# A change to a kernel

A Trainium2 kernel in Tile for eight cores. Each change is traced through the code before it is run; then its result is given, and at the end why.

## The inputs

From the reference program:

~~~python
D_MODEL = 1024
BATCH = 1
SEQ = 512
DEPTH = 2
CTX_LEN = 256
GRID_W = 64
HEAD_DIM = 64
GLA_HEADS = 4
GLA_DK = 32
GLA_DV = 64
GLA_RANK = 16
GLA_TAU = 16.0
GLA_CHUNK = 64
NAT_HEADS = 4
NAT_WIN_ROWS = 8
NAT_WIN_COLS = 16
SWA_Q_HEADS = 8
SWA_KV_HEADS = 2
SWA_WINDOW = 128
SWA_BLOCK = SWA_WINDOW
ROPE_BASE = 10000.0
N_EXPERTS = 16
EXPERT_FF = 1024
CAPACITY_FACTOR = 2
NORM_EPS = 1e-6
GLA_WIDTH = GLA_HEADS * GLA_DV
NAT_WIDTH = NAT_HEADS * HEAD_DIM
SWA_WIDTH = SWA_Q_HEADS * HEAD_DIM
MIX_WIDTH = GLA_WIDTH + NAT_WIDTH + SWA_WIDTH
KV_WIDTHS = (GLA_HEADS * GLA_DK, GLA_WIDTH, GLA_RANK, GLA_RANK, NAT_WIDTH, NAT_WIDTH, SWA_KV_HEADS * HEAD_DIM, SWA_KV_HEADS * HEAD_DIM)
Q_WIDTHS = (GLA_HEADS * GLA_DK, GLA_WIDTH, NAT_WIDTH, SWA_WIDTH)
KV_WIDTH = sum(KV_WIDTHS)
IN_WIDTH = KV_WIDTH + sum(Q_WIDTHS)
kernel_name = 'hybrid_dit_gla_natten_swa_ecmoe'
_drawn_inputs = setup_float32
def setup_float32(seed: int = 0) -> dict:
    key = jax.random.key(0)
    ks = jax.random.split(key, 18)
    def nrm(k, shape, scale):
        return jax.random.normal(k, shape, jnp.float32) * scale
    return {
        'x': nrm(ks[0], (BATCH, SEQ, D_MODEL), 1.0),
        'c': nrm(ks[1], (BATCH, D_MODEL), 1.0),
        'ctx': nrm(ks[2], (BATCH, CTX_LEN, D_MODEL), 1.0),
        'c_ctx': nrm(ks[3], (D_MODEL,), 1.0),
        'w_mod': nrm(ks[4], (DEPTH, D_MODEL, 6 * D_MODEL), 0.5 * D_MODEL ** -0.5),
        'b_mod': nrm(ks[5], (DEPTH, 6 * D_MODEL), 0.02),
        'norm_gains': 1.0 + nrm(ks[6], (DEPTH, 4, D_MODEL), 0.05),
        'w_in': nrm(ks[7], (DEPTH, D_MODEL, IN_WIDTH), D_MODEL ** -0.5),
        'w_out': nrm(ks[8], (DEPTH, MIX_WIDTH, D_MODEL), MIX_WIDTH ** -0.5),
        'gla_a_up': nrm(ks[9], (DEPTH, 2, GLA_RANK, GLA_HEADS * GLA_DK), GLA_RANK ** -0.5),
        'gla_a_bias': 1.0 + nrm(ks[10], (DEPTH, 2, GLA_HEADS * GLA_DK), 0.5),
        'gla_norm': 1.0 + nrm(ks[11], (DEPTH, GLA_DV), 0.05),
        'nat_rpb': nrm(ks[12], (DEPTH, NAT_HEADS, 2 * NAT_WIN_ROWS - 1, 2 * NAT_WIN_COLS - 1), 0.02),
        'swa_sink': nrm(ks[13], (DEPTH, SWA_Q_HEADS), 0.5),
        'w_router': nrm(ks[14], (DEPTH, D_MODEL, N_EXPERTS), D_MODEL ** -0.5),
        'w_gate': nrm(ks[15], (DEPTH, N_EXPERTS, D_MODEL, EXPERT_FF), D_MODEL ** -0.5),
        'w_up': nrm(ks[16], (DEPTH, N_EXPERTS, D_MODEL, EXPERT_FF), D_MODEL ** -0.5),
        'w_down': nrm(ks[17], (DEPTH, N_EXPERTS, EXPERT_FF, D_MODEL), EXPERT_FF ** -0.5),
    }
def setup_float32(seed=0):
    import zlib
    import numpy as np
    out = dict(_drawn_inputs(seed))
    spreads = {}
    factors = {'nat_rpb': 8.0, 'swa_sink': 8.0}
    for name, (base, spread) in spreads.items():
        noise = np.random.default_rng([zlib.crc32(name.encode()), seed]).standard_normal(out[name].shape)
        drawn = base * np.exp(spread * noise) if base else spread * noise
        out[name] = __import__('jax').numpy.asarray(drawn.astype(out[name].dtype))
    for name, factor in factors.items():
        out[name] = (out[name] * factor).astype(out[name].dtype)
    return out
def setup_inputs():
    return {k: jnp.asarray(v).astype(jnp.bfloat16) for k, v in setup_float32(0).items()}
~~~

## The kernel

This version passes the check below. Parts that the changes do not touch are left out, as marked.

~~~python
import numpy as np
import concourse.bass as bass
from concourse import mybir
F32 = mybir.dt.float32
F16 = mybir.dt.float16
BF = mybir.dt.bfloat16
ACT = mybir.ActivationFunctionType
ALU = mybir.AluOpType
AX = mybir.AxisListType
NEG = -30000.0
ALL = ("core_a", "core_b", "hbm")
GROUPS = [list(range(8))]
def input_shard_spec():
    return {
        "x": (None, ALL, None),
        "ctx": (None, ALL, None),
        "w_mod": (None, None, ALL),
        "b_mod": (None, ALL),
        "w_gate": (None, ALL, None, None),
        "w_up": (None, ALL, None, None),
        "w_down": (None, ALL, None, None),
    }
def _tables():
# ... lines 24 to 127 left out
    t["iota"] = np.tile(np.arange(64, dtype=np.float32), (128, 1))
# ... lines 129 to 142 left out
    def pack(parts, dt):
        n = sum(p.shape[-1] for p in parts)
        out = np.zeros((8, 128, n), dt)
        o = 0
        for p in parts:
            p = np.broadcast_to(p, (8,) + p.shape) if p.ndim == 2 else p
            out[:, :p.shape[1], o:o + p.shape[2]] = p
            o += p.shape[2]
        return out.reshape(1024, n)
    f32 = [("ident32", 0), ("cumf", 0), ("cumb", 0), ("rev", 0), ("slotm", 1), ("reset", 0), ("esel", 1), ("iota", 0), ("erow", 1)]
    f16 = [("gsel", 1), ("bsel", 1), ("ident16", 0), ("natsel", 1), ("rope", 1), ("swam", 1), ("glam", 0), ("rsum", 0)]
# ... lines 154 to 166 left out
    t["offs"] = offs
    return t
def kernel(tc, ins, outs):
    nc = tc.nc
    from contextlib import ExitStack
    with ExitStack() as st:
        _body(tc, nc, ins, outs, st)
def _body(tc, nc, ins, outs, st):
    V, S, PE, G = nc.vector, nc.scalar, nc.tensor, nc.gpsimd
# ... lines 176 to 184 left out
    T = _tables()
    offs = T["offs"]
    misc = px.tile([128, 512], F32, name="misc")
    turn = [0]
    def small():
        turn[0] = (turn[0] + 1) % 4
        return misc[:, 64 * turn[0]:64 * turn[0] + 64]
    def busy(n, on=None, bank=None, rows_=128, wts=None):
        for _ in range(n):
            gate(PE.matmul(misc[:] if bank is None else bank, lhsT=id16[:, 0:rows_] if wts is None else wts[:, 0:rows_], rhs=tab("swam") if wts is None else wts[:, 0:512], start=True, stop=True), on)
    def mm(shape, dt=F32, nm="mm"):
        return pm.tile(shape, dt, name=nm, tag="mm")
    def big(shape, dt=F32, nm="big"):
        return pb.tile(shape, dt, name=nm, tag="big")
    def gate(d, on):
        if on is not None:
            tc.add_manual_dep(d.ins, on.ins.name, mybir.DependencyInfo(mybir.DependencyClass.Sync, mybir.DependencyReason.DATA), reason="pace")
    gb = sp.tile([48, 2, 128], BF, name="gb")
    bb = sp.tile([7, 2, 128], BF, name="bb")
    rb = sp.tile([120, 4, 32], BF, name="rb")
# ... lines 205 to 207 left out
    cs = sp.tile([128, 2, 8], BF, name="cs")
# ... lines 209 to 211 left out
    def load_mod(l, on=None):
        wm = wp.tile([128, 8, 768], BF, name=f"wm{l}", tag="wd0")
        src = ins["w_mod"][l, :, :].rearrange("(p k) n -> p k n", p=128)
        for hh in range(0, 8, 2):
            gate(nc.sync.dma_start(out=wm[:, hh:hh + 2, :], in_=src[:, hh:hh + 2, :]), on)
        wms.append(wm)
# ... lines 218 to 222 left out
    x = sp.tile([96, 1024], F32, name="x")
    xb = sp.tile([96, 1024], BF, name="xb", tag="hx")
    tF16 = sp.tile([128, T["F16"].shape[1]], F16, name="tF16")
    tF32 = sp.tile([128, T["F32"].shape[1]], F32, name="tF32")
    tBF = sp.tile([128, T["BF"].shape[1]], BF, name="tBF")
    ts = sp.tile([24, 576], F16, name="ts")
    oh = sp.tile([128, 16, 64], F16, name="oh", tag="B8")
# ... lines 230 to 242 left out
    def tab(name, rows=128):
        o, w = offs[name]
        if name == "modsel":
            return ts[:]
        src = tF32 if name in ("ident32", "cumf", "cumb", "rev", "slotm", "reset", "esel", "iota", "erow") else tF16
        return src[0:rows, o:o + w]
    id16, id32 = tab("ident16"), tab("ident32")
    rope, swam = tab("rope", 64), tab("swam")
# ... lines 251 to 255 left out
    tiel, tiec = tBF[:, 0:560], tBF[:, 560:832]
    ones32 = sp.tile([128, 96], F32, name="ones32")
    G.memset(ones32[:], 1.0)
    eps = sp.tile([128, 1], F32, name="eps")
    V.memset(eps[:], 1e-6)
    V.tensor_copy(out=x[:], in_=xb[:])
    se = sp.tile([128, 16], F32, name="se")
    sT = sp.tile([128, 2, 8], F16, name="sT")
    csf = cs[:].rearrange("p j k -> p (j k)")
    S.activation(out=se[:], in_=csf, func=ACT.Exp, scale=-1.0)
    V.tensor_scalar(out=se[:], in0=se[:], scalar1=1.0, scalar2=None, op0=ALU.add)
    V.reciprocal(out=se[:], in_=se[:])
    V.tensor_tensor(out=sT[:].rearrange("p j k -> p (j k)"), in0=se[:], in1=csf, op=ALU.mult)
    MR = [sp.tile([24, 8, 128], F16, name=f"MR{l}") for l in range(2)]
    def make_mod(l):
        if l == 0:
            gp_, ps = mm([128, 12])[:], mm([128, 6, 2])[:]
        else:
            gp_, ps = misc[:, 256:268], misc[:, 272:284].rearrange("p (t j) -> p t j", j=2)
        PE.matmul(gp_, lhsT=gb[:, l, :], rhs=gsel, start=True, stop=True)
        mg = sp.tile([128, 12], F32, name="mg", tag="mg")
        V.tensor_copy(out=mg[:], in_=gp_)
        PE.matmul(ps.rearrange("p t j -> p (t j)"), lhsT=bb[:, l, :], rhs=bsel, start=True, stop=False)
        for k in range(8):
            for t in range(6):
                PE.matmul(ps[:, t, :], lhsT=wms[l][:, k, 128 * t:128 * t + 128], rhs=sT[:, :, k], start=False, stop=(k == 7 and t == 5))
        return ps, mg
    def share_mod(l, ps, mg):
        m32 = sp.tile([128, 12], F32, name="m32", tag="m32")
        mh = sp.tile([128, 24], F16, name="mh", tag="mh")
        V.tensor_tensor(out=m32[:], in0=ps.rearrange("p t j -> p (t j)"), in1=mg[:], op=ALU.mult)
        V.tensor_copy(out=mh[:, 0:12], in_=m32[:])
        V.tensor_tensor(out=mh[:, 12:24], in0=m32[:], in1=mh[:, 0:12], op=ALU.subtract)
        tp = mm([24, 128], F16)
        PE.transpose(tp[:], mh[:], id16)
        mrow = sp.tile([24, 128], F16, name=f"mrow{l}")
        mop = V.tensor_copy(out=mrow[:], in_=tp[:])
        with tc.collective(replica_groups=GROUPS, shared_outs=[MR[l][:]], sems=1) as cc:
            i1 = cc.remote_dma_broadcast_einops(MR[l][:], mrow[:], remote_sem=cc.sems[0], repeat="R p n -> S p R n")
            cc.wait_inc(cc.sems[0], i1, acquire=[MR[l][:]])
        return mop
    def one(shape=(128, 512)):
        return pb.tile(list(shape), F32, name="one", tag="big")
    W = {}
    def load_in(l, on=None, part=None):
        if part in (None, 0):
            W["in", l] = wp.tile([128, 8, 2336], BF, name=f"win{l}", tag="win")
        wi = W["in", l]
        src = ins["w_in"][l, :, :].rearrange("(k p) n -> p k n", p=128)
        for i, (c0, c1) in enumerate(((416, 800), (800, 1184), (0, 416), (1184, 1312), (1824, 2336), (1312, 1824))):
            if part is None or part == (0, 1, 2, 2, 2, 3)[i]:
                gate(nc.sync.dma_start(out=wi[:, :, c0:c1], in_=src[:, :, c0:c1]), on)
    def load_w(l, key, on=None, n=2):
        tg, nm, e = {"out": ("wd1", "w_out", None), "g0": ("wg0", "w_gate", 0), "u0": ("wu0", "w_up", 0), "d0": ("wd0", "w_down", 0),
                     "g1": ("win", "w_gate", 1), "u1": (None, "w_up", 1), "d1": ("wd1", "w_down", 1)}[key]
        if key == "g1":
            gu = wp.tile([128, 2, 8, 1024], BF, name=f"gu{l}", tag="win")
            W["g1", l] = gu[:, 0]
            W["u1", l] = gu[:, 1]
        elif key != "u1":
            W[key, l] = wp.tile([128, 8, 1024], BF, name=f"{key}_{l}", tag=tg)[:]
        w = W[key, l]
        src = (ins[nm][l, :, :] if e is None else ins[nm][l, e, :, :]).rearrange("(k p) n -> p k n", p=128)
        for k in range(0, 8, n):
            gate(nc.sync.dma_start(out=w[:, k:k + n, :], in_=src[:, k:k + n, :]), on)
    load_in(0, part=0)
    mrow_op = share_mod(0, *make_mod(0))
    load_in(0, mrow_op, part=1)
    nc.sync.dma_start(out=tF16[:, nE:], in_=dF16[bass.ds(spid * 128, 128), nE:])
    bias = sp.tile([128, 2, 2, 512], F16, name="bias")
    tp = mm([128, 64])
    PE.matmul(tp[:], lhsT=rb[:].rearrange("p g d -> p (g d)"), rhs=natsel, start=True, stop=True)
    rH = sp.tile([128, 2, 4, 8], F16, name="rH")
    V.tensor_copy(out=rH[:].rearrange("d h x r -> d x h r"), in_=tp[:].rearrange("d (x h r) -> d x h r", h=2, r=8))
    pss = [big([128, 2, 16, 32]) for _ in range(2)]
    for a in range(16):
        for hp in range(2):
            for b in range(4):
                PE.matmul(pss[b // 2][64 * hp:64 * hp + 64, b % 2, a, :], lhsT=oh[32 * b:32 * b + 32, a, :], rhs=rH[32 * b:32 * b + 32, hp, :, :], start=True, stop=True, tile_position=(32 * b, 64 * hp))
    bv = bias[:].rearrange("p l i (b r a) -> p b (l i) r a", b=4, r=8)
    for b in range(4):
        i_ = pss[b // 2][:, b % 2].rearrange("p a (x r) -> p x r a", r=8)
        if b % 2 == 0:
            V.tensor_copy(out=bv[:, b], in_=i_)
        else:
            S.activation(out=bv[:, b], in_=i_, func=ACT.Copy)
    qbd = sp.tile([128, 2, 2, 64], F16, name="qbd")
    G.memset(qbd[:], 0.0)
    qcbd = sp.tile([128, 2, 2, 32], F16, name="qcbd")
    G.memset(qcbd[:], 0.0)
    qsL = sp.tile([128, 2, 4, 64], F16, name="qsL")
    G.memset(qsL[:], 0.0)
    qcs = sp.tile([128, 2, 4, 32], F16, name="qcs")
    G.memset(qcs[:], 0.0)
    qb = sp.tile([128, 2, 4, 96], F32, name="qb")
    G.memset(qb[:], 0.0)
    qi = sp.tile([128, 2, 4, 96], F16, name="qi")
    G.memset(qi[:], 0.0)
    Pg = sp.tile([96, 2, 4, 96], F16, name="Pg")
    G.memset(Pg[:], 0.0)
    Wup = sp.tile([33, 2, 256], BF, name="Wup")
    G.memset(Wup[:], 0.0)
    gaT = sp.tile([33, 96], F16, name="gaT")
    G.memset(gaT[:], 1.0)
    ones = sp.tile([1, 128], F16, name="ones")
    G.memset(ones[:], 1.0)
    sinkc = sp.tile([128, 2, 4], F16, name="sinkc")
    sinkx = sp.tile([128, 2, 2], F16, name="sinkx")
    sinkr = sp.tile([1, 16], BF, name="sinkr")
    gng = sp.tile([96, 2, 64], BF, name="gng")
    wr = sp.tile([128, 2, 8, 16], BF, name="wr")
    def sink_setup():
        sps = mm([128, 2, 8])
        PE.matmul(sps[:].rearrange("p l h -> p (l h)"), lhsT=ones[:], rhs=sinkr[:], start=True, stop=True)
        for hp in range(2):
            V.tensor_copy(out=sinkc[64 * hp:64 * hp + 64], in_=sps[64 * hp:64 * hp + 64].rearrange("p l (i h) -> p l i h", h=2)[:, :, :, hp])
        for hp in range(4):
            V.tensor_copy(out=sinkx[32 * hp:32 * hp + 32], in_=sps[32 * hp:32 * hp + 32].rearrange("p l (g h) -> p l g h", h=4)[:, :, :, hp])
    def rstd_of(src, n, ncols, rows, tagp):
        r = rp.tile([rows, ncols], F32, name="rstd", tag="rstd" + tagp)
        S.activation(out=r[:], in_=src, func=ACT.Ln, scale=1.0 / n, bias=eps[0:rows, :])
        S.activation(out=r[:], in_=r[:], func=ACT.Exp, scale=-0.5)
        return r
    def sumsq(src, rows):
        junk = sp.tile([96, 1024], F16, name="junk", tag="junk")
        ss = rp.tile([96, 1], F32, name="ss", tag="ss")
        S.activation(out=junk[0:rows, :], in_=src, func=ACT.Square, accum_out=ss[0:rows, :])
        return ss
    def mod_rows(l, j, alloc=(mm, mm)):
        out = []
        for hf in range(2):
            ps = alloc[hf]([96, 512])
            for i in range(4 * hf, 4 * hf + 4):
                R_, t = divmod(8 * j + i, 6)
                last = PE.matmul(ps[:, 128 * (i - 4 * hf):128 * (i - 4 * hf) + 128], lhsT=modsel[:, t, :], rhs=MR[l][:, R_, :], start=True, stop=True)
            out.append(ps)
        return out, last
    def mods(l, ph):
        A, first = mod_rows(l, 3 * ph + 1)
        SH, _ = mod_rows(l, 3 * ph, (mm, one))
        return A, SH, first
    def mods_post(l, ph):
        GP = sp.tile([96, 1024], F16, name=f"GP{l}{ph}", tag="GP")
        ps, _ = mod_rows(l, 3 * ph + 2)
        for hf in range(2):
            S.activation(out=GP[:, 512 * hf:512 * hf + 512], in_=ps[hf][:], func=ACT.Copy)
        return GP
    HV = (slice(0, 512), slice(512, 1024))
    def rstd_bias(parts, rows, first):
        b = rp.tile([96, 1], F32, name="rb_", tag="rb_")
        V.tensor_scalar(out=b[0:rows], in0=parts[0:rows, first:first + 1], scalar1=1.0 / 1024, scalar2=1e-6, op0=ALU.mult, op1=ALU.add)
        return b
    qop = [None]
    def rstd2(parts, rows, b, second):
        q = rp.tile([96, 1], F32, name="rs_", tag="rs_")
        S.activation(out=q[0:rows], in_=parts[0:rows, second:second + 1], func=ACT.Ln, scale=1.0 / 1024, bias=b[0:rows])
        qop[0] = S.activation(out=q[0:rows], in_=q[0:rows], func=ACT.Exp, scale=-0.5)
        return q[0:rows]
    def sq_half(src, parts, hf, rows):
        junk = sp.tile([96, 512], F16, name="junk", tag="junk")
        return S.activation(out=junk[0:rows, :], in_=src, func=ACT.Square, accum_out=parts[0:rows, hf:hf + 1])
    def residual(ops, GP, rows, sw=1, out=None):
        parts = rp.tile([96, 2], F32, name="pa", tag="pa")
        t = sp.tile([96, 1024], F32, name="t", tag="t")
# ... lines 420 to 425 left out
        p2 = rp.tile([96, 2], F32, name="pa", tag="pa")
        for hf in range(2):
            d = V.scalar_tensor_tensor(out=(x if out is None else out)[0:rows, HV[hf]], in0=t[0:rows, HV[hf]], scalar=q, in1=x[0:rows, HV[hf]], op0=ALU.mult, op1=ALU.add)
        return p2, d
    def prenorm(A, SH, rows, out, parts):
        t = sp.tile([96, 1024], F32, name="t", tag="t")
        for hf in range(2):
            sq_half(x[0:rows, HV[hf]], parts, hf, rows)
            if hf == 1:
                b = rstd_bias(parts, rows, 0)
            V.tensor_tensor(out=t[0:rows, HV[hf]], in0=x[0:rows, HV[hf]], in1=A[hf][0:rows, :], op=ALU.mult)
        q = rstd2(parts, rows, b, 1)
        for hf in range(2):
            V.scalar_tensor_tensor(out=out[0:rows, HV[hf]], in0=t[0:rows, HV[hf]], scalar=q, in1=SH[hf][0:rows, :], op0=ALU.mult, op1=ALU.add)
        return q
    def make_router(l):
        at = mm([128, 2, 8, 2])
# ... lines 443 to 446 left out
        asb = sp.tile([128, 2, 8, 2], F32, name="asb", tag="asb")
        V.tensor_copy(out=asb[:], in_=at[:])
        WA = sp.tile([128, 2, 8, 2, 16], F32, name="WA", tag="WA")
        for i in range(2):
            for j in range(2):
                G.tensor_tensor(out=WA[:, i, :, j, :], in0=wr[:, l, :, :], in1=asb[:, i, :, j].unsqueeze(2).broadcast_to([128, 8, 16]), op=ALU.mult)
        return WA
    def router_cst(WA):
        cp = mm([96, 2, 16])
        for k in range(8):
            PE.matmul(cp[:], lhsT=ones32[:, 0:96], rhs=WA[:, 1, k, :, :], start=(k == 0), stop=(k == 7))
        cst = sp.tile([96, 16], F32, name="cst", tag="cst")
        V.tensor_copy(out=cst[0:64], in_=cp[0:64, 0, :])
        V.tensor_copy(out=cst[64:96], in_=cp[64:96, 1, :])
        return cst
    for l in range(2):
        two = l == 0
        rows = 96 if two else 64
        if l == 0:
# ... lines 466 to 468 left out
            for d in range(2):
                gate(nc.gpsimd.dma_start(out=Wup[16 * d:16 * d + 16, :, 128 * d:128 * d + 128], in_=ins["gla_a_up"][:, d, :, :].rearrange("l r n -> r l n")), mrow_op)
            gate(nc.gpsimd.dma_start(out=Wup[32:33, :, :], in_=ins["gla_a_bias"][:, :, :].rearrange("l d n -> l (d n)").unsqueeze(0)), mrow_op)
            gate(nc.gpsimd.dma_start(out=sinkr[:], in_=ins["swa_sink"][:, :].rearrange("l h -> (l h)").unsqueeze(0)), mrow_op)
            gate(nc.gpsimd.dma_start(out=gng[:], in_=ins["gla_norm"][:, :].unsqueeze(0).broadcast_to([96, 2, 64])), mrow_op)
        wi = W["in", l]
        h16 = sp.tile([96, 1024], F16, name="h16", tag="h16")
        if l == 0:
            parts = rp.tile([96, 2], F32, name="pa", tag="pa")
        prenorm(A, SH, 96, h16, parts)
        tp = mm([128, 8, 96], F16)
        hT = sp.tile([128, 8, 96], F16, name="hT", tag="hT")
# ... lines 481 to 488 left out
        def proj(c0, n):
            ps = mm([96, 512])
            for k in range(8):
                PE.matmul(ps[:, 0:n], lhsT=hT[:, k, :], rhs=wi[:, k, c0:c0 + n], start=(k == 0), stop=(k == 7))
            return ps
        k16 = sp.tile([96, 384], F16, name="k16", tag="k16")
        v16 = sp.tile([96, 384], F16, name="v16", tag="v16")
        q16 = sp.tile([96, 768], F16, name="q16", tag="h16")
        def do_rope(dst, ps, c0, nh):
            src = ps[0:64, c0:c0 + 64 * nh]
            tt = sp.tile([64, 2, 512], F16, name="tt", tag="t")
# ... lines 500 to 513 left out
        ps = proj(928, 256)
# ... lines 515 to 517 left out
        ps = proj(416, 512)
        V.tensor_copy(out=k16[:, 0:256], in_=ps[:, 0:256])
        S.activation(out=v16[:, 0:256], in_=ps[:, 256:512], func=ACT.Copy)
        ps = proj(0, 416)
        gk = sp.tile([96, 128], F32, name="gk", tag="gk")
        ga = sp.tile([96, 32], F32, name="ga", tag="ga")
        gv16 = sp.tile([96, 256], F16, name="gv16", tag="gv16")
        V.tensor_copy(out=gk[:], in_=ps[:, 0:128])
        V.tensor_copy(out=ga[:], in_=ps[:, 384:416])
        S.activation(out=gv16[:], in_=ps[:, 128:384], func=ACT.Copy)
        kT = sp.tile([128, 3, 96], F16, name="kT", tag="junk")
# ... lines 529 to 532 left out
        KT = sp.tile([128, 8, 288], F16, name="KT", tag="B9")
        VV = sp.tile([128, 6, 384], F16, name="VV", tag="C4")
        VL, VC = VV[:, 0:4, :], VV[:, 4:6, :]
# ... lines 536 to 549 left out
        V.tensor_copy(out=gaT[0:32, :], in_=tp[:])
# ... lines 551 to 553 left out
        la = sp.tile([96, 256], F32, name="la", tag="lA")
        lt = sp.tile([96, 256], F32, name="lt", tag="lt")
# ... lines 556 to 558 left out
        V.scalar_tensor_tensor(out=la[:], in0=zp, scalar=0.0, in1=lt[:], op0=ALU.min, op1=ALU.subtract)
        for d in range(2):
            PE.matmul(rps[:, 128 * d:128 * d + 128], lhsT=rev[:, 96 * d:96 * d + 96], rhs=la[:, 128 * d:128 * d + 128], start=True, stop=True)
        ekd = sp.tile([96, 2, 128], F32, name="ekd", tag="eg")
        S.activation(out=ekd[:].rearrange("p d k -> p (d k)"), in_=rps, func=ACT.Exp)
        kd = sp.tile([96, 2, 128], F16, name="kd", tag="kd")
        V.tensor_tensor(out=kd[:], in0=ekd[:], in1=gk[:].unsqueeze(1).broadcast_to([96, 2, 128]), op=ALU.mult)
# ... lines 566 to 569 left out
        E4 = sp.tile([128, 4, 2, 96], F32, name="E4", tag="mlo")
        e1, e2, e2p, e2m = (E4[:, i_] for i_ in range(4))
        S.activation(out=e1[:], in_=cps[:, :, 0:96], func=ACT.Exp)
        V.tensor_scalar(out=e2[:], in0=cps[:, :, 96:192], scalar1=-80.0, scalar2=80.0, op0=ALU.max, op1=ALU.min)
        S.activation(out=e2p[:], in_=e2[:], func=ACT.Exp)
        S.activation(out=e2m[:], in_=e2[:], func=ACT.Exp, scale=-1.0)
        smsg = sp.tile([128, 264], F16, name="smsg", tag="smsg")
# ... lines 577 to 580 left out
        V.tensor_copy(out=smsg[:, 0:256], in_=stp.rearrange("p s f -> p (s f)"))
        shi = smsg[:, 256:260].rearrange("p (d k) -> p d k", d=2)
        slo = smsg[:, 260:264].rearrange("p (d k) -> p d k", d=2)
        V.tensor_scalar(out=shi, in0=cps[:, :, 192:194], scalar1=NEG, scalar2=None, op0=ALU.max)
        V.scalar_tensor_tensor(out=slo, in0=cps[:, :, 192:194], scalar=NEG, in1=shi, op0=ALU.max, op1=ALU.subtract)
        GS = sp.tile([128, 8, 264], F16, name="GS", tag="B8")
# ... lines 587 to 592 left out
        ps = proj(1824, 512)
        qr = sp.tile([96, 512], F16, name="qr", tag="la")
# ... lines 595 to 600 left out
        ps = proj(1184, 128)
        gq = sp.tile([96, 128], F32, name="gq", tag="gq")
        V.tensor_scalar(out=gq[:], in0=ps[:, 0:128], scalar1=float(32 ** -0.5), scalar2=None, op0=ALU.mult)
# ... lines 604 to 611 left out
        gw = sp.tile([96, 256], F32, name="gw", tag="gw")
        pg = {}
        def p_nat():
            pg["n"] = proj(1568, 256)
        def p_natq():
            S.activation(out=q16[:, 0:256], in_=pg["n"][:, 0:256], func=ACT.Copy)
        def p_natT():
            tp = pg["t"] = mm([128, 2, 96], F16)
            for i in range(2):
                PE.transpose(tp[:, i, :], q16[:, 128 * i:128 * i + 128], id16[0:96, 0:96])
        def p_natc():
            tp = pg["t"]
            for hp in range(2):
                p_ = slice(64 * hp, 64 * hp + 64)
                V.tensor_scalar(out=qbd[p_, :, hp, :], in0=tp[p_, :, 0:64], scalar1=0.125, scalar2=None, op0=ALU.mult)
                if two:
                    V.tensor_scalar(out=qcbd[p_, :, hp, :], in0=tp[p_, :, 64:96], scalar1=0.125, scalar2=None, op0=ALU.mult)
        def p_gate(k0, k1):
            if k0 == 0:
                pg["g"] = mm([96, 512])
            for k in range(k0, k1):
                PE.matmul(pg["g"][:, 0:256], lhsT=hT[:, k, :], rhs=wi[:, k, 1312:1568], start=(k == 0), stop=(k == 7))
        def p_silu():
            ps = pg["g"]
            eg = sp.tile([96, 256], F32, name="eg", tag="eg")
            S.activation(out=eg[:], in_=ps[:, 0:256], func=ACT.Exp, scale=-1.0)
            S.activation(out=eg[:], in_=eg[:], func=ACT.Ln, bias=1.0)
            S.activation(out=eg[:], in_=eg[:], func=ACT.Exp, scale=-1.0)
            pg["e"] = eg
        def p_gw():
            V.tensor_tensor(out=gw[:], in0=pg["g"][:, 0:256], in1=pg["e"][:], op=ALU.mult)
            G.tensor_tensor(out=gw[:].rearrange("p (h d) -> p h d", h=4), in0=gw[:].rearrange("p (h d) -> p h d", h=4), in1=gng[:, l, :].unsqueeze(1).broadcast_to([96, 4, 64]), op=ALU.mult)
        kqT = sp.tile([128, 2, 96], F32, name="kqT", tag="kqT")
        ktl = sp.tile([128, 2, 96], F32, name="ktl", tag="ktl")
        gm = glam.rearrange("p (d h i) -> p d h i", d=2, h=4)
        def l_transpose():
            tp = mm([128, 2, 96])
            PE.transpose(tp[:, 0, :], gk[:], id32[0:96, 0:96])
            PE.transpose(tp[:, 1, :], gq[:], id32[0:96, 0:96])
            V.tensor_copy(out=kqT[:], in_=tp[:])
            V.tensor_tensor(out=ktl[:], in0=e2m[:], in1=kqT[:, 0:1, :].broadcast_to([128, 2, 96]), op=ALU.mult)
        def l_queries():
            for h in range(4):
                G.tensor_tensor(out=qb[32 * h:32 * h + 32, :, h, :], in0=e2p[32 * h:32 * h + 32, :, :], in1=kqT[32 * h:32 * h + 32, 1:2, :].broadcast_to([32, 2, 96]), op=ALU.mult)
            for h in range(4):
                G.tensor_tensor(out=qi[32 * h:32 * h + 32, :, h, :], in0=e1[32 * h:32 * h + 32, :, :], in1=kqT[32 * h:32 * h + 32, 1:2, :].broadcast_to([32, 2, 96]), op=ALU.mult)
        l_transpose()
        l_queries()
        WA = make_router(l)
        def l_scores(d):
            ps = mm([96, 4, 96])
            PE.matmul(ps[0:64, :, 0:64], lhsT=ktl[:, d, 0:64], rhs=qb[:, d, :, 0:64], start=True, stop=True)
            if two:
                PE.matmul(ps[64:96, :, 64:96], lhsT=ktl[:, d, 64:96], rhs=qb[:, d, :, 64:96], start=True, stop=True)
            V.tensor_tensor(out=Pg[0:64, d, :, 0:64], in0=ps[0:64, :, 0:64], in1=gm[0:64, d, :, :], op=ALU.mult)
            if two:
                V.tensor_tensor(out=Pg[64:96, d, :, 64:96], in0=ps[64:96, :, 64:96], in1=gm[64:96, d, :, 0:32], op=ALU.mult)
        mixT = sp.tile([128, 8, 96], F16, name="mixT", tag="hT")
        KTv = KT[:].rearrange("d r (i t) -> d r i t", i=3)
        def keys(i, p_, lat):
            return KTv[p_, :, i, 0:64 if lat else 96].rearrange("d r (b a) -> d b r a", a=16) if lat else KTv[p_, :, i, 64:96].rearrange("d r (b a) -> d b r a", a=16)
        every = slice(0, 128)
        tiles = [("s", 0), ("s", 1), ("s", 2), ("s", 3)] + [("cs", 0), ("cs", 1)] * two + [("n", 0), ("n", 1)] + [("cn", 0)] * two
        nt = len(tiles)
        D = [{} for _ in range(nt)]
        def t_score(j, n=0):
            kind, i = tiles[j]
            d = D[j]
            ps = d["ps"] = big([128, 1024])
            busy(n, bank=ps[:, 0:512])
            half = lambda g: slice(64 * g, 64 * g + 64)
            if kind == "s":
# ... lines 684 to 704 left out
        def t_max(j):
            d = D[j]
            d["nm"] = rp.tile([128, 1], F32, name="nm", tag="nm")
            V.tensor_reduce(out=d["nm"][:], in_=d["ps"][:, 0:d["n"]], axis=AX.X, op=ALU.max, negate=True)
        def t_exp(j):
            d = D[j]
            d["P"] = rp.tile([128, 769], F16, name="P", tag="P")
            d["sm"] = rp.tile([128, 1], F32, name="sm", tag="sm")
            S.activation(out=d["P"][:, 0:d["n"]], in_=d["ps"][:, 0:d["n"]], func=ACT.Exp, bias=d["nm"][:], scale=1.0, accum_out=d["sm"][:])
        def t_norm(j):
            d = D[j]
            sm, P = d["sm"], d["P"]
            V.reciprocal(out=sm[:], in_=sm[:])
            V.tensor_scalar(out=P[:, 0:d["nk"]], in0=P[:, 0:d["nk"]], scalar1=sm[:], scalar2=None, op0=ALU.mult)
        def t_transpose(j):
            d = D[j]
            d["tp"] = mm([128, 6, 128], F16)
            for b in range(d["nk"] // 128):
                PE.transpose(d["tp"][:, b, :], d["P"][:, 128 * b:128 * b + 128], id16)
        def t_copy(j):
            d = D[j]
            d["PT"] = rp.tile([128, 6, 128], F16, name="PT", tag="PT")
            nb = d["nk"] // 128
            S.activation(out=d["PT"][:, 0:nb].rearrange("p b q -> p (b q)"), in_=d["tp"][:, 0:nb].rearrange("p b q -> p (b q)"), func=ACT.Copy)
        def t_out(j):
# ... lines 730 to 732 left out
            PT = d["PT"]
# ... lines 734 to 745 left out
        def t_mix(j):
            kind, i = tiles[j]
            op = D[j]["op"]
            if kind in ("s", "n"):
                V.tensor_copy(out=mixT[:, (4 + i) if kind == "s" else (2 + i), 0:64], in_=op)
            else:
                t0 = 4 + 2 * i if kind == "cs" else 2
                V.tensor_copy(out=mixT[:, t0:t0 + 2, 64:96], in_=op.rearrange("p (i q) -> p i q", i=2))
        g = {}
        nk = 2 if two else 1
        def g_weights():
            S4 = sp.tile([128, 4, 8], F32, name="S4", tag="S4")
            come = V.tensor_tensor(out=S4[:], in0=GS[:, :, 256:260].rearrange("p r c -> p c r"), in1=GS[:, :, 260:264].rearrange("p r c -> p c r"), op=ALU.add)
            vv = sp.tile([128, 4, 16], F32, name="vv", tag="vv")
            sv = slotm.rearrange("p (m t s) -> p m t s", m=2, t=4)
            V.tensor_tensor(out=vv[:].rearrange("p (k d) s -> p k (d s)", k=2), in0=S4[:].rearrange("p c r -> p (c r)").unsqueeze(1).broadcast_to([128, 2, 32]), in1=sv[:, 0, :, :].rearrange("p (k d) s -> p k (d s)", k=2), op=ALU.mult)
            vi = sp.tile([128, 4, 16], F32, name="vi", tag="vi")
            V.tensor_tensor_scan(out=vi[:].rearrange("p t s -> p (t s)"), data0=reset, data1=vv[:].rearrange("p t s -> p (t s)"), initial=0.0, op0=ALU.mult, op1=ALU.add)
            wv = g["wv"] = sp.tile([128, 4, 16], F32, name="wv", tag="wv")
# ... lines 765 to 770 left out
            S.activation(out=wv[:], in_=wv[:], func=ACT.Exp)
            return come
        def g_prod(d):
            if d == 0:
                g["lat"] = sp.tile([128, 2, 16, 64], F16, name="prl", tag="t")
                if two:
                    g["ctx"] = sp.tile([128, 2, 8, 64], F16, name="prc", tag="mhi")
            for hf in range(2):
                c = 2 * d + (1 if (hf == 0) == (d == 0) else 0)
                (V if two or d == 0 else G).tensor_tensor(out=g["lat"][:, d, 8 * hf:8 * hf + 8, :], in0=GS[:, :, 64 * c:64 * c + 64], in1=g["wv"][:, d, 8 * hf:8 * hf + 8].unsqueeze(2).broadcast_to([128, 8, 64]), op=ALU.mult)
            if two:
                c = 2 * d + 1
                G.tensor_tensor(out=g["ctx"][:, d], in0=GS[:, :, 64 * c:64 * c + 64], in1=g["wv"][:, 2 + d, 8 * d:8 * d + 8].unsqueeze(2).broadcast_to([128, 8, 64]), op=ALU.mult)
        def g_comb():
            cb = g["cb"] = mm([128, 2, 2, 64])
            for s_ in range(16):
                PE.matmul(cb[:, 0], lhsT=id16, rhs=g["lat"][:, :, s_, :], start=(s_ == 0), stop=(s_ == 15))
            if two:
                for s_ in range(8):
                    PE.matmul(cb[:, 1], lhsT=id16, rhs=g["ctx"][:, :, s_, :], start=(s_ == 0), stop=(s_ == 7))
        def g_diag():
            sb = g["sb"] = sp.tile([128, 2, 2, 64], F16, name="sbd", tag="sbd")
            S.activation(out=sb[:, 0:nk], in_=g["cb"][:, 0:nk], func=ACT.Copy)
        def g_inter():
            ip = g["ip"] = mm([96, 256])
            for h in range(4):
                for k_, (r0, r1) in enumerate(((0, 64), (64, 96))[0:nk]):
                    for d in range(2):
                        PE.matmul(ip[r0:r1, 64 * h:64 * h + 64], lhsT=qi[:, d, h, r0:r1], rhs=g["sb"][:, k_, d, :], start=(d == 0), stop=False, skip_group_check=True)
                for d in range(2):
                    PE.matmul(ip[0:rows, 64 * h:64 * h + 64], lhsT=Pg[0:rows, d, h, 0:rows], rhs=gv16[0:rows, 64 * h:64 * h + 64], start=False, stop=d == 1, skip_group_check=True)
        def g_sq():
            osq = g["osq"] = sp.tile([96, 256], F32, name="osq", tag="la")
            S.activation(out=osq[0:rows], in_=g["ip"][0:rows], func=ACT.Square)
            gt = g["gt"] = sp.tile([96, 256], F32, name="gt", tag="lt")
            V.tensor_tensor(out=gt[0:rows], in0=g["ip"][0:rows], in1=gw[0:rows], op=ALU.mult)
            oss = g["oss"] = sp.tile([96, 4], F32, name="oss", tag="oss")
            V.tensor_reduce(out=oss[0:rows], in_=osq[0:rows].rearrange("p (h d) -> p h d", h=4), axis=AX.X, op=ALU.add)
            g["r"] = rstd_of(oss[0:rows, :], 64, 4, rows, "g")
        def g_norm():
            gmix = g["gmix"] = sp.tile([96, 256], F16, name="gmix", tag="gmix")
            V.tensor_tensor(out=gmix[0:rows].rearrange("p (h d) -> p h d", h=4), in0=g["gt"][0:rows].rearrange("p (h d) -> p h d", h=4), in1=g["r"][:].unsqueeze(2).broadcast_to([rows, 4, 64]), op=ALU.mult)
        def g_mixT():
            tp = mm([128, 2, 96], F16)
            for i in range(2):
                PE.transpose(tp[:, i, 0:rows], g["gmix"][0:rows, 128 * i:128 * i + 128], id16[0:rows, 0:rows])
            V.tensor_copy(out=mixT[:, 0:2, 0:rows], in_=tp[:, :, 0:rows])
        yo = {}
        def w_out(k, first=False, last=False):
            for hf in range(2):
                PE.matmul(yo["p"][hf][0:rows, :], lhsT=mixT[:, k, 0:rows], rhs=W["out", l][:, k, 512 * hf:512 * hf + 512], start=first, stop=last)
        g0 = 3
        ET = mybir.EngineType
        with tc.manual_schedule(engines={ET.PE, ET.Activation, ET.DVE}):
            for it in range(nt + 3):
                if it < nt:
                    t_score(it, 2 if it >= nt - 3 else 0)
                elif it == nt:
                    yo["p"] = [one([96, 512])]
                    busy(4, bank=yo["p"][0][:], rows_=96)
                elif it == nt + 1:
                    yo["p"].append(one([96, 512]))
                    busy(2, bank=yo["p"][0][:], rows_=96)
                if it == 0:
                    p_nat()
# ... lines 836 to 865 left out
                if it == nt + 1:
                    GP = mods_post(l, 0)
# ... lines 868 to 892 left out
                    g_inter()
                    g_sq()
                elif it == g0 + 5:
                    g_norm()
            g_mixT()
            for k in (2, 3, 0, 1):
                w_out(k, last=(k == 1))
        yp = yo["p"]
        parts, _ = residual(yp, GP, rows)
        A, SH, _ = mods(l, 1)
        if two:
            mod1 = make_mod(1)
        hx = sp.tile([96, 1024], F16, name="hx", tag="hx")
        tpb = big([128, 8, 128])
        xT = sp.tile([128, 8, 96], F32, name="xT", tag="mhi")
        for k in range(8):
            PE.transpose(tpb[:, k, 0:rows], x[0:rows, 128 * k:128 * k + 128], id32[0:rows, 0:rows])
        q = prenorm(A, SH, rows, hx, parts)
        for hf in range(2):
            S.activation(out=xT[:, 4 * hf:4 * hf + 4, 0:rows], in_=tpb[:, 4 * hf:4 * hf + 4, 0:rows], func=ACT.Copy)
        lq = mm([96, 2, 16])
        for k in range(8):
            PE.matmul(lq[0:rows, 0:rows // 32 - 1, :], lhsT=xT[:, k, 0:rows], rhs=WA[:, 0, k, 0:rows // 32 - 1, :], start=(k == 0), stop=(k == 7))
        lp = sp.tile([96, 16], F32, name="lp", tag="lp")
        for j, (r0, r1) in enumerate(((0, 64), (64, 96))[0:2 if two else 1]):
            V.scalar_tensor_tensor(out=lp[r0:r1], in0=lq[r0:r1, j, :], scalar=q[r0:r1], in1=cst[r0:r1], op0=ALU.mult, op1=ALU.add)
        nm = rp.tile([96, 1], F32, name="nmr", tag="nmr")
        sm = rp.tile([96, 1], F32, name="smr", tag="smr")
        aff = sp.tile([96, 16], F32, name="aff", tag="aff")
        V.tensor_reduce(out=nm[0:rows], in_=lp[0:rows, :], axis=AX.X, op=ALU.max, negate=True)
        ai = S.activation(out=aff[0:rows], in_=lp[0:rows, :], func=ACT.Exp, bias=nm[0:rows], scale=1.0, accum_out=sm[0:rows])
        with tc.issue_after(ai.ins):
            S.preload_act_table_set("silu_and_others")
        V.reciprocal(out=sm[0:rows], in_=sm[0:rows])
        V.tensor_scalar(out=aff[0:rows], in0=aff[0:rows], scalar1=sm[0:rows], scalar2=None, op0=ALU.mult)
        tp = mm([16, 96])
        PE.transpose(tp[:, 0:rows], aff[0:rows, :], id32[0:rows, 0:rows])
        affT = sp.tile([16, rows], F32, name=f"affT{l}", tag="affT")
        V.tensor_copy(out=affT[:], in_=tp[:, 0:rows])
        AT = sp.tile([16, 8, rows], F32, name=f"AT{l}", tag="mlo")
        HL = sp.tile([128, 4, 1024], F16, name="HL", tag="B9")
        HC = sp.tile([128, 2, 1024], F16, name="HC", tag="C4")
        nbt = 6 if two else 4
        AC = sp.tile([128, nbt, 16], F32, name=f"AC{l}", tag="AC")
        so = [AT[:], AC[:], HL[:]] + ([HC[:]] if two else [])
        with tc.collective(replica_groups=GROUPS, shared_outs=so, sems=4) as cc:
            i1 = cc.remote_dma_broadcast_einops(AT[:], affT[:], remote_sem=cc.sems[0], repeat="R e t -> S e R t")
            i4 = cc.remote_dma_broadcast_einops(AC[:, 0:4, :], aff[0:64, :], remote_sem=cc.sems[3], repeat="R (b a) f -> S (R a) b f", sizes={"a": 16})
            if two:
                i4 += cc.remote_dma_broadcast_einops(AC[:, 4:6, :], aff[64:96, :], remote_sem=cc.sems[3], repeat="R (b a) f -> S (R a) b f", sizes={"a": 16})
            i2 = cc.remote_dma_broadcast_einops(HL[:], hx[0:64, :], remote_sem=cc.sems[1], repeat="R (b a) f -> S (R a) b f", sizes={"a": 16})
            if two:
                i3 = cc.remote_dma_broadcast_einops(HC[:], hx[64:96, :], remote_sem=cc.sems[2], repeat="R (b a) f -> S (R a) b f", sizes={"a": 16})
            cc.wait_inc(cc.sems[0], i1, acquire=[AT[:]])
            cc.wait_inc(cc.sems[3], i4, acquire=[AC[:]])
            cc.wait_inc(cc.sems[1], i2, acquire=[HL[:]])
            if two:
                cc.wait_inc(cc.sems[2], i3, acquire=[HC[:]])
        groups = [(0, 4, 64, 512, tiel)] + ([(1, 2, 32, 256, tiec)] if two else [])
        Sel = {}
        ns = 96 if two else 64
        am = sp.tile([128, nbt, 2, 16], F32, name=f"am{l}", tag="am")
        acolt = sp.tile([128, nbt, 2], F32, name=f"acol{l}", tag="acol")
        a16t = sp.tile([128, nbt, 2], F16, name=f"a16{l}", tag="a16")
        V.tensor_tensor(out=am[:], in0=AC[:].unsqueeze(2).broadcast_to([128, nbt, 2, 16]), in1=erow.rearrange("p (e f) -> p e f", e=2).unsqueeze(1).broadcast_to([128, nbt, 2, 16]), op=ALU.mult)
        got = V.tensor_reduce(out=acolt[:], in_=am[:], axis=AX.X, op=ALU.add)
# ... lines 959 to 963 left out
        for kind, nb, cap, ntok, tie in groups:
            b0 = 0 if kind == 0 else 4
            acol, a16 = acolt[:, b0:b0 + nb, :], a16t[:, b0:b0 + nb, :]
            rank = sp.tile([128, 2, 4], F32, name="rank", tag=f"rank{kind}")
            sel = sp.tile([128, 2, 4, cap], F16, name="sel", tag=["la", "kd"][kind])
            Sel[kind] = (acol, a16, rank, sel)
        rowps = {}
        def rows_of(e):
            for kind, nb, cap, ntok, tie in groups:
                t0, tpc = (64, 32) if kind else (0, 64)
                rowp = rowps[e, kind] = mm([128, 512]) if e == 1 else one()
                PE.matmul(rowp[:, 0:ntok], lhsT=esel[:, e:e + 1].broadcast_to([16, 128]), rhs=AT[:, :, t0:t0 + tpc], start=True, stop=True)
        def select(e):
            for kind, nb, cap, ntok, tie in groups:
                t0 = 0 if kind == 0 else 64
                tpc = 64 if kind == 0 else 32
                acol, a16, rank, sel = Sel[kind]
                pad = 16 * (nb - 1)
                rowp = rowps[e, kind]
                for b in range(nb):
                    junk = rp.tile([128, 512], F16, name="jk", tag="P")
                    V.scalar_tensor_tensor(out=junk[:, 0:ntok], in0=rowp[:, 0:ntok], scalar=acol[:, b, e:e + 1], in1=tie[:, pad - 16 * b:pad - 16 * b + ntok], op0=ALU.subtract, op1=ALU.is_gt, accum_out=rank[:, e, b:b + 1])
                for b in range(nb):
                    (G if e == 1 and kind == 0 else V).tensor_scalar(out=sel[:, e, b, :], in0=iota[:, 0:cap], scalar1=rank[:, e, b:b + 1], scalar2=None, op0=ALU.is_equal)
        sgA = sp.tile([128, 512], F16, name="sgA", tag="eg")
        sgB = sp.tile([96, 256], F16, name="sgB", tag="gq")
        gcA = sp.tile([128, 1], F32, name="gcA", tag="gcA")
        gcB = sp.tile([96, 1], F32, name="gcB", tag="gcB")
        ysA = sp.tile([128, 1024], F16, name="ysA", tag="ysb")
        ysB = sp.tile([96, 1024], F16, name="ysB", tag="h16")
        if not two:
            yT = sp.tile([128, 8, 2, 64], F16, name="yT", tag="t")
# ... lines 996 to 998 left out
        def place(e, kind):
            return (64 * e, 64, sgA, gcA, ysA) if kind == 0 else (64 - 64 * e, 32, sgB, gcB, ysB)
        def gather(e):
            xsT = sp.tile([128, 8, ns], F16, name=f"xsT{l}{e}", tag=["mhi", "hT"][e])
            first = None
            for kp in range(2):
                xp = mm([128, 4, ns])
                for kk in range(4):
                    k = 4 * kp + kk
                    for kind, nb, cap, ntok, tie in groups:
                        H = HL if kind == 0 else HC
                        r0 = 64 * kind
                        for b in range(nb):
                            m_ = PE.matmul(xp[:, kk, r0:r0 + cap], lhsT=H[:, b, 128 * k:128 * k + 128], rhs=Sel[kind][3][:, e, b, :], start=(b == 0), stop=(b == nb - 1))
                            first = m_
                o_, i_ = xsT[:, 4 * kp:4 * kp + 4].rearrange("p k s -> p (k s)"), xp[:].rearrange("p k s -> p (k s)")
                S.activation(out=o_, in_=i_, func=ACT.Copy)
            return xsT, first
        def slots(e):
            for kind, nb, cap, ntok, tie in groups:
                r0, n, sg_, gc, ys = place(e, kind)
                gp = mm([128, 1])
                tp = mm([128, 512], F16)
                acol, a16, rank, sel = Sel[kind]
                for b in range(nb):
                    PE.matmul(gp[r0:r0 + cap, :], lhsT=sel[:, e, b, :], rhs=a16[:, b, e:e + 1], start=(b == 0), stop=(b == nb - 1))
                for b in range(nb):
                    PE.transpose(tp[r0:r0 + cap, 128 * b:128 * b + 128], sel[:, e, b, :], id16)
                V.tensor_copy(out=gc[r0:r0 + cap, :], in_=gp[r0:r0 + cap, :])
                V.tensor_copy(out=sg_[r0:r0 + cap, 0:128 * nb], in_=tp[r0:r0 + cap, 0:128 * nb])
        def expert(e, xsT, mid):
            pad = two and e == 1
            M = 128 if pad else ns
            m0 = 0 if two or e == 0 else 64
            hid = (sp if e == 1 else rp).tile([128, 8, M], F16, name=f"hid{l}{e}", tag="junk" if e == 1 else "P")
            if pad:
                G.memset(hid[:, :, 32:64], 0.0)
            for fg in range(2):
                gp = mm([128, 4, ns])
                up = mm([128, 4, ns])
                for pt, key in ((gp, "g"), (up, "u")):
                    w = W[f"{key}{e}", l]
                    for f in range(4):
                        ft = 4 * fg + f
                        for k in range(8):
                            PE.matmul(pt[:, f, :], lhsT=w[:, k, 128 * ft:128 * ft + 128], rhs=xsT[:, k, :], start=(k == 0), stop=(k == 7))
                sg = rp.tile([128, 4, ns], F32, name=f"sg{l}", tag="PT")
                last = S.activation(out=sg[:], in_=gp[:], func=ACT.Silu)
                f0 = 4 * fg
                if pad:
                    V.tensor_tensor(out=hid[:, f0:f0 + 4, 64:128], in0=sg[:, :, 0:64], in1=up[:, :, 0:64], op=ALU.mult)
                    V.tensor_tensor(out=hid[:, f0:f0 + 4, 0:32], in0=sg[:, :, 64:96], in1=up[:, :, 64:96], op=ALU.mult)
                else:
                    V.tensor_tensor(out=hid[:, f0:f0 + 4, :], in0=sg[:], in1=up[:], op=ALU.mult)
            mid()
            if not two:
                dT = [one([128, 4, 64]), one([128, 4, 64])]
                w = W[f"d{e}", l]
                for dt in range(8):
                    for k in range(8):
                        PE.matmul(dT[dt // 4][:, dt % 4, :], lhsT=w[:, k, 128 * dt:128 * dt + 128], rhs=hid[:, k, :], start=(k == 0), stop=(k == 7))
                S.activation(out=yT[:, 0:4, e, :], in_=dT[0][:], func=ACT.Copy)
                V.tensor_copy(out=yT[:, 4:8, e, :], in_=dT[1][:])
                if e == 0:
                    for hf in range(2):
                        tp = mm([128, 4, 128], F16)
                        for i in range(4):
                            PE.transpose(tp[:, i, :], yT[:, 4 * hf + i].rearrange("p e s -> p (e s)"), id16)
                        o_, i_ = ysA[:, 512 * hf:512 * hf + 512], tp[:].rearrange("p i s -> p (i s)")
                        if hf == 0:
                            S.activation(out=o_, in_=i_, func=ACT.Copy, scale=gcA[:])
                        else:
                            V.tensor_scalar(out=o_, in0=i_, scalar1=gcA[:], scalar2=None, op0=ALU.mult)
                return last
            dp = [one(), one()]
            w = W[f"d{e}", l]
            for hf in range(2):
                for k in range(8):
                    PE.matmul(dp[hf][m0:m0 + M, :], lhsT=hid[:, k, :], rhs=w[:, k, 512 * hf:512 * hf + 512], start=(k == 0), stop=(k == 7))
            for hf in range(2):
                for kind, nb, cap, ntok, tie in groups[::-1]:
                    r0, n, sg_, gc, ys = place(e, kind)
                    o_, i_ = ys[r0:r0 + n, 512 * hf:512 * hf + 512], dp[hf][r0:r0 + n, :]
                    if hf == 0:
                        S.activation(out=o_, in_=i_, func=ACT.Copy, scale=gc[r0:r0 + n, :])
                    else:
                        V.tensor_scalar(out=o_, in0=i_, scalar1=gc[r0:r0 + n, :], scalar2=None, op0=ALU.mult)
            return last
        rows_of(1)
        rows_of(0)
        select(1)
        xs1, first = gather(1)
        if two:
            share_mod(1, *mod1)
        select(0)
        expert(1, xs1, lambda: slots(1))
        xs0, _ = gather(0)
        if two:
            load_in(1)
        last = expert(0, xs0, lambda: slots(0))
        with tc.issue_after(last.ins):
            S.preload_act_table_set("natural_log_exp_and_others")
        YL = sp.tile([128, 4, 1024], F16, name="YL", tag="B8")
        YC = sp.tile([128, 2, 1024], F16, name="YC", tag="t")
        RL = sp.tile([128, 4, 1024], F16, name="RL", tag="B9")
        RC = sp.tile([128, 2, 1024], F16, name="RC", tag="C4")
        pieces = [(1, b) for b in range(2)] * two + [(0, b) for b in range(4)]
        kinds = (1, 0) if two else (0,)
        so = [RL[:]] + ([RC[:]] if two else [])
        j = 0
        for hf in range(2):
            for kind, b in pieces:
                Y, sg_, ys = (YC, sgB, ysB) if kind else (YL, sgA, ysA)
                sc = mm([128, 512]) if hf == 0 or j % 2 else one()
                PE.matmul(sc[:], lhsT=sg_[:, 128 * b:128 * b + 128], rhs=ys[:, HV[hf]], start=True, stop=True)
                onact = j not in (4, 6, 8, 10) if two else j % 2 == 0
                j += 1
                if onact:
                    S.activation(out=Y[:, b, HV[hf]], in_=sc[:], func=ACT.Copy)
                else:
                    V.tensor_copy(out=Y[:, b, HV[hf]], in_=sc[:])
        with tc.collective(replica_groups=GROUPS, shared_outs=so, sems=2 * len(kinds)) as cc:
            inc = [0] * 4
            for hf in range(2):
                for kind, b in pieces:
                    Y, R_ = (YC, RC) if kind else (YL, RL)
# ... lines 1125 to 1130 left out
        GP = mods_post(l, 1)
        yp = [one([96, 512]), one([96, 512])]
        busy(8)
        rsl = rsum[:, 0:256].rearrange("p (b t) -> p b t", b=4)
        rsc = rsum[:, 256:320].rearrange("p (b t) -> p b t", b=2)
# ... lines 1136 to 1141 left out
        if l == 1:
            xo = sp.tile([64, 1024], BF, name="xo", tag="h16")
        parts, upd = residual(yp, GP, rows, 0, None if two else xo)
        if two:
            load_w(1, "out", upd)
            A, SH, _ = mods(1, 0)
    XO = sp.tile([128, 2, 4, 512], BF, name="XO", tag="B8")
# ... lines 1149 to 1157 left out
~~~

## The check

Each version is built for the chip and then run in the instruction-level simulator with its race detector on. The run must end, and the outputs must be finite and agree with the reference within bounds. A version can fail by a data race, a semaphore race, a deadlock, NaN or inf, wrong values, a read of memory that it has not written, or a refusal by the build. The simulator fills memory that was never written with NaN and refuses most reads of bytes that still belong to an earlier tile. Tile gives a tile its slot at its first write; tiles of one tag take their slots in the order in which the code first writes them, while other ready work may be reordered; a deadlock over slots is found when the kernel is built.

## Change 1, to the kernel above

~~~diff
--- before.py
+++ after.py
@@ -279,11 +279,11 @@
         for k in range(8):
             for t in range(6):
                 PE.matmul(ps[:, t, :], lhsT=wms[l][:, k, 128 * t:128 * t + 128], rhs=sT[:, :, k], start=False, stop=(k == 7 and t == 5))
-        return ps, mg
-    def share_mod(l, ps, mg):
         m32 = sp.tile([128, 12], F32, name="m32", tag="m32")
+        V.tensor_tensor(out=m32[:], in0=ps.rearrange("p t j -> p (t j)"), in1=mg[:], op=ALU.mult)
+        return m32
+    def share_mod(l, m32):
         mh = sp.tile([128, 24], F16, name="mh", tag="mh")
-        V.tensor_tensor(out=m32[:], in0=ps.rearrange("p t j -> p (t j)"), in1=mg[:], op=ALU.mult)
         V.tensor_copy(out=mh[:, 0:12], in_=m32[:])
         V.tensor_tensor(out=mh[:, 12:24], in0=m32[:], in1=mh[:, 0:12], op=ALU.subtract)
         tp = mm([24, 128], F16)
@@ -319,7 +319,7 @@
         for k in range(0, 8, n):
             gate(nc.sync.dma_start(out=w[:, k:k + n, :], in_=src[:, k:k + n, :]), on)
     load_in(0, part=0)
-    mrow_op = share_mod(0, *make_mod(0))
+    mrow_op = share_mod(0, make_mod(0))
     load_in(0, mrow_op, part=1)
     nc.sync.dma_start(out=tF16[:, nE:], in_=dF16[bass.ds(spid * 128, 128), nE:])
     bias = sp.tile([128, 2, 2, 512], F16, name="bias")
@@ -916,6 +916,7 @@
         lp = sp.tile([96, 16], F32, name="lp", tag="lp")
         for j, (r0, r1) in enumerate(((0, 64), (64, 96))[0:2 if two else 1]):
             V.scalar_tensor_tensor(out=lp[r0:r1], in0=lq[r0:r1, j, :], scalar=q[r0:r1], in1=cst[r0:r1], op0=ALU.mult, op1=ALU.add)
+        busy(4)
         nm = rp.tile([96, 1], F32, name="nmr", tag="nmr")
         sm = rp.tile([96, 1], F32, name="smr", tag="smr")
         aff = sp.tile([96, 16], F32, name="aff", tag="aff")
@@ -929,6 +930,7 @@
         PE.transpose(tp[:, 0:rows], aff[0:rows, :], id32[0:rows, 0:rows])
         affT = sp.tile([16, rows], F32, name=f"affT{l}", tag="affT")
         V.tensor_copy(out=affT[:], in_=tp[:, 0:rows])
+        busy(6)
         AT = sp.tile([16, 8, rows], F32, name=f"AT{l}", tag="mlo")
         HL = sp.tile([128, 4, 1024], F16, name="HL", tag="B9")
         HC = sp.tile([128, 2, 1024], F16, name="HC", tag="C4")
@@ -1089,7 +1091,7 @@
         select(1)
         xs1, first = gather(1)
         if two:
-            share_mod(1, *mod1)
+            share_mod(1, mod1)
         select(0)
         expert(1, xs1, lambda: slots(1))
         xs0, _ = gather(0)
~~~

### Trace

1. Hunks in order.
 - `make_mod` now allocates `m32` (tag "m32", [128, 12] F32, SBUF), computes `ps * mg` into it and returns it. `share_mod` takes `m32` and loses that multiply.
 - The layer-0 call drops its star.
 - `busy(4)` is added after the `lp` loop, in both layers: four matmuls into all of `misc`, one PSUM bank.
 - `busy(6)` is added after the copy into `affT`, on the same bank.
 - `share_mod(1, *mod1)` becomes `share_mod(1, mod1)`.

2. Names and call signatures. `make_mod(0)` returns one tile and `share_mod(0, make_mod(0))` passes two arguments to `def share_mod(l, m32)`. In layer 0, `mod1 = make_mod(1)` holds a tile and `share_mod(1, mod1)` passes it under `if two`. In `share_mod` the names `ps` and `mg` are no longer used: the remaining lines read `m32`, `mh`, `tp`, `mrow` and `MR[l]`. Every name is bound.

3. The moved multiply: operands. For l = 0, `ps` is an "mm" tile viewed [128, 6, 2]; for l = 1 it is `misc[:, 272:284]` viewed [128, 6, 2]. The rearrange gives 12 columns against `mg` [128, 12]. One input is PSUM and the other SBUF, so the Vector limit of one PSUM tensor input holds. Output is F32 in SBUF. The read comes after the last of the 1 + 48 matmuls in program order, and the overlap on `ps` makes it wait for them.

4. Do the new filler matmuls destroy the layer-1 modulation? `make_mod(1)` leaves `gp_` in columns 256 to 267 and `ps` in 272 to 283 of `misc`. `busy(4)` writes columns 0 to 511 with `start=True`. With the old split, `ps` would have been read after it, in `share_mod(1)`, and would have held filler. Now `V.tensor_copy(out=mg[:], in_=gp_)` and the multiply into `m32` both precede `busy` in program order. The first filler matmul overwrites what they read, so Tile must hold it until both Vector reads finish. After that only `m32`, in SBUF, carries the value. The moved line closes the question.

5. Can a filler matmul land inside the open accumulation of `make_mod(1)`? Its 48 matmuls use `start=False` after the `bb` matmul, and a `first_mm` in that bank would clear the written bits, as the Trainium skill says of PSUM. The filler output covers columns 272 to 283 too, so it is a write after writes and after the read of `m32`; it cannot be moved ahead of them.

6. Other live contents of `misc`. `small()` hands out columns 0 to 255 in four turns. Visible code between the `lp` loop and the end of the layer makes no `small()` call; `lq`, `tp`, `rowp`, `gp` and `cp` are "mm" or "big" tiles. Some users of `small()` are in left-out lines (`t_out` is partly left out), but `t_mix` consumes `op` before `w_out`, whose result feeds `residual`, hence before the filler in program order. Layer 1 redefines what it needs, and the later `busy(8)` already overwrites the bank after both layers' selection.

7. Filler operands: `id16[:, 0:128]` and `tab("swam")` are F16 slices of `tF16` over 128 partitions. The rest of `tF16` is loaded by the DMA into `tF16[:, nE:]` long before. `misc` has 512 F32 columns, one bank. The `swam` width is built in left-out lines, but the existing `busy(8)` issues exactly this instruction, so its shapes agree. Nothing reads the product.

8. Slots and cycles. `m32` is first written for l = 0, read by two Vector operations in `share_mod(0)`, then written for l = 1 in `make_mod(1)`. The old tile's readers come far earlier, so the slot is free. The new tile lives until `share_mod(1)`, and no third "m32" tile exists. `mg` now ends sooner. SBUF does not grow.

9. Does the Vector engine now wait on something behind it? The multiply waits for the matmuls of `make_mod(1)`, which need `wms[1]`, `bb`, `sT` and the `misc` bank; the previous `misc` readers are earlier. `prenorm` on Vector follows, and no matmul of `make_mod(1)` needs it. The filler on PE waits for the multiply, and the transpose of `aff` after `busy(4)` waits for Vector work that depends only on `lq` and `q`, issued before the filler. No edge turns back.

10. Bank conflict: the filler writes the bank that Vector reads for `mg` and `m32`. The write and reads overlap in bytes, so they are ordered. The following Vector and Scalar work (`nm`, `aff`, `affT`) touches SBUF and separate "mm" tiles, which never share `misc`'s bank.

11. Weighing. The riskiest new access is `busy(4)` over columns 272 to 283, and it is closed by the multiply into `m32` moved into `make_mod`, ahead of the filler. Left-out users of `misc` are a small remaining doubt. The forecast is that the version runs and agrees with the reference.

Verdict before the run: it passes the check (chance of passing: 93 in 100).

### Result

The version passed the check.

## Why change 1 passed

A near version produced NaN or inf:

~~~text
concourse.bass_interp.WorkerFailure: Worker process crashed during simulation: 1 (exit code 1), 4 (exit code 1), 6 (exit code 1), 8 (exit code 1)
Worker 1 raised bass_rust.NonfiniteError: hx_2647 has 7683 nonfinite elements, 11.72332763671875%
(The other workers' errors are in this exception's `raised`, and on stderr.)
~~~

From that version to this one:

~~~diff
--- before.py
+++ after.py
@@ -280,9 +280,9 @@
             for t in range(6):
                 PE.matmul(ps[:, t, :], lhsT=wms[l][:, k, 128 * t:128 * t + 128], rhs=sT[:, :, k], start=False, stop=(k == 7 and t == 5))
-        return ps, mg
-    def share_mod(l, ps, mg):
         m32 = sp.tile([128, 12], F32, name="m32", tag="m32")
+        V.tensor_tensor(out=m32[:], in0=ps.rearrange("p t j -> p (t j)"), in1=mg[:], op=ALU.mult)
+        return m32
+    def share_mod(l, m32):
         mh = sp.tile([128, 24], F16, name="mh", tag="mh")
-        V.tensor_tensor(out=m32[:], in0=ps.rearrange("p t j -> p (t j)"), in1=mg[:], op=ALU.mult)
         V.tensor_copy(out=mh[:, 0:12], in_=m32[:])
         V.tensor_tensor(out=mh[:, 12:24], in0=m32[:], in1=mh[:, 0:12], op=ALU.subtract)
@@ -320,5 +320,5 @@
             gate(nc.sync.dma_start(out=w[:, k:k + n, :], in_=src[:, k:k + n, :]), on)
     load_in(0, part=0)
-    mrow_op = share_mod(0, *make_mod(0))
+    mrow_op = share_mod(0, make_mod(0))
     load_in(0, mrow_op, part=1)
     nc.sync.dma_start(out=tF16[:, nE:], in_=dF16[bass.ds(spid * 128, 128), nE:])
@@ -1092,5 +1092,5 @@
         xs1, first = gather(1)
         if two:
-            share_mod(1, *mod1)
+            share_mod(1, mod1)
         select(0)
         expert(1, xs1, lambda: slots(1))
~~~

The riskiest place is `misc`, one [128, 512] F32 tile. In layer 0, `make_mod(1)` leaves the layer-1 modulation sums in `misc[:, 272:284]`, while `busy(4)` and `busy(6)` each run `PE.matmul(misc[:] ...)` with `start=True` over all 512 columns before `share_mod(1, ...)` is reached.

What keeps it right is the multiply moved into `make_mod`: `V.tensor_tensor(out=m32[:], in0=ps.rearrange(...), in1=mg[:], op=ALU.mult)`. It reads `misc` ahead of the filler in program order, so the overwriting matmuls wait for it, and only `m32` in SBUF lives on until `share_mod(1, mod1)`. The deciding rule comes from the code and Tile's dependency tracking: a write waits for the reads that precede it in program order, while a read that follows it gets the new data.

The near version lacked only that move. There `share_mod` multiplied `ps` after both fillers, so it used filler products of `id16` and `tab("swam")`. Those would pass through `mh`, `mrow` and `MR[1]` into layer 1's `mods`. The message names only `hx_2647`, with 7683 nonfinite elements; 7683 is 11.72% of 65536, that is 64 × 1024, which fits `hx[0:64, :]`, the slice that the broadcast into `HL` reads in either layer; `prenorm` writes `hx` in halves of 512 columns. The layer must be 1, because the values that differ reach `hx` only through `MR[1]`. The path from wrong modulation to nonfinite values, likely by overflow in F16, is not printed in the message.

On a chip. No chip run of this version is shown, and a pass in the simulator leaves that open.

The trace in hindsight. Step 4 decided it: both reads of `misc` by `make_mod(1)` precede the filler. Step 6 says "Layer 1 redefines what it needs, and the later `busy(8)` already overwrites the bank after both layers' selection". The second half holds for the visible code. Step 6 also rested on left-out lines (`t_out`), and step 7 on the unprinted `swam` width. The result settles these for the simulator. Step 5's "48 matmuls use `start=False`" recounts as 8 × 6 = 48. Step 8's "no third "m32" tile exists" holds, since `make_mod` is called for 0 and 1 in the printed lines. Step 2's "passes two arguments" is right. Step 9's "depends only on `lq` and `q`" is too narrow: the `lp` loop also reads `cst`, and `aff` comes from an `Exp` on the Scalar engine that is issued after `busy(4)`. Its conclusion stands, since none of that work reads the filler's product.

To carry over. When filler matmuls are added that write a whole scratch PSUM tile, list every value parked in that tile and check that its last read comes before the filler in program order.
